# A change to a kernel

A Trainium2 kernel in Tile. Each change is traced through the code before it is run; then its result is given, and at the end why.

## The inputs

From the reference program:

~~~python
D_MODEL = 1024
BATCH = 1
SEQ = 256
DEPTH = 1
DEC_BATCH = 8
DEC_SEQ = 1
PAST_LEN = 1024
PAGE_SIZE = 128
MIX_WIDTH = D_MODEL
ATT_WIDTH = MIX_WIDTH // 2
CONV_CH = MIX_WIDTH - ATT_WIDTH
HEAD_DIM = 64
N_HEADS = ATT_WIDTH // HEAD_DIM
ROPE_DIM = HEAD_DIM // 4
ROPE_THETA = 500000.0
MOBA_BLOCK = 256
MOBA_TOPK = 3
Q_CHUNK = 32
ATT_SCALE = HEAD_DIM ** -0.5
CONV_K = 3
PROJ_WIDTH = 3 * ATT_WIDTH + 3 * CONV_CH
SPLIT_POINTS = (ATT_WIDTH, 2 * ATT_WIDTH, 3 * ATT_WIDTH,
                3 * ATT_WIDTH + CONV_CH, 3 * ATT_WIDTH + 2 * CONV_CH)
N_EXPERT_GROUPS = 4
EXPERTS_PER_GROUP = 8
N_EXPERTS = N_EXPERT_GROUPS * EXPERTS_PER_GROUP
EXPERT_TOPK = 2
EXPERT_FF = D_MODEL // 4
RMS_EPS = 1e-6
kernel_name = "hymba_moba_shortconv_hiermoe_step"
_drawn_inputs = setup_inputs
def setup_inputs(seed: int = 0) -> dict:
    key = jax.random.key(seed)
    ks = jax.random.split(key, 20)
    f32 = jnp.float32
    n_pages = PAST_LEN // PAGE_SIZE
    n_used = DEC_BATCH * n_pages
    n_phys = n_used + max(1, n_used // 4)
    page_table = jax.random.permutation(ks[0], n_phys)[:n_used].reshape(DEC_BATCH, n_pages).astype(jnp.int32)
    nrm = lambda k, shape, s: jax.random.normal(k, shape, f32) * s
    return {
        "x_prompt": nrm(ks[1], (BATCH, SEQ, D_MODEL), 1.0),
        "x_sample": nrm(ks[2], (DEC_BATCH, DEC_SEQ, D_MODEL), 1.0),
        "cache_k": nrm(ks[3], (DEPTH, n_phys, PAGE_SIZE, N_HEADS, HEAD_DIM), 1.0),
        "cache_v": nrm(ks[4], (DEPTH, n_phys, PAGE_SIZE, N_HEADS, HEAD_DIM), 1.0),
        "state_conv": nrm(ks[5], (DEPTH, DEC_BATCH, CONV_K - 1, CONV_CH), 1.0),
        "page_table": page_table,
        "g_mix": 1.0 + nrm(ks[6], (DEPTH, D_MODEL), 0.02),
        "w_in": nrm(ks[7], (DEPTH, D_MODEL, PROJ_WIDTH), D_MODEL ** -0.5),
        "conv_w": nrm(ks[8], (DEPTH, CONV_K, CONV_CH), CONV_K ** -0.5),
        "w_out": nrm(ks[9], (DEPTH, MIX_WIDTH, D_MODEL), MIX_WIDTH ** -0.5),
        "g_ffn": 1.0 + nrm(ks[10], (DEPTH, D_MODEL), 0.02),
        "w_router_group": nrm(ks[11], (DEPTH, D_MODEL, N_EXPERT_GROUPS), D_MODEL ** -0.5),
        "b_router_group": nrm(ks[12], (DEPTH, N_EXPERT_GROUPS), 0.01),
        "w_router_expert": nrm(ks[13], (DEPTH, D_MODEL, N_EXPERTS), D_MODEL ** -0.5),
        "b_router_expert": nrm(ks[14], (DEPTH, N_EXPERTS), 0.01),
        "w_gate": nrm(ks[15], (DEPTH, N_EXPERTS, D_MODEL, EXPERT_FF), D_MODEL ** -0.5),
        "w_up": nrm(ks[16], (DEPTH, N_EXPERTS, D_MODEL, EXPERT_FF), D_MODEL ** -0.5),
        "w_down": nrm(ks[17], (DEPTH, N_EXPERTS, EXPERT_FF, D_MODEL), EXPERT_FF ** -0.5),
        "g_final": 1.0 + nrm(ks[18], (D_MODEL,), 0.02),
    }
def setup_inputs(seed=0):
    import zlib
    import numpy as np
    out = dict(_drawn_inputs(seed))
    spreads = {}
    factors = {'b_router_group': 6.541, 'b_router_expert': 6.555, 'g_final': 2.904}
    for name, (base, spread) in spreads.items():
        noise = np.random.default_rng([zlib.crc32(name.encode()), seed]).standard_normal(out[name].shape)
        drawn = base * np.exp(spread * noise) if base else spread * noise
        out[name] = __import__('jax').numpy.asarray(drawn.astype(out[name].dtype))
    for name, factor in factors.items():
        out[name] = (out[name] * factor).astype(out[name].dtype)
    return out
~~~

## The kernel

This version passes the check below. Parts that the changes do not touch are left out, as marked.

~~~python
from contextlib import ExitStack
import numpy as np
import concourse.bass as bass
import concourse.tile as tile
from concourse import mybir
from concourse.bass import ds
from concourse.masks import make_causal_mask, make_identity
from concourse._compat import with_exitstack
F32 = mybir.dt.float32
F32R = mybir.dt.float32r
BF = mybir.dt.bfloat16
I32 = mybir.dt.int32
AF = mybir.ActivationFunctionType
OP = mybir.AluOpType
AX = mybir.AxisListType
D = 1024
# ... lines 17 to 23 left out
CAP = 32
NE = 32
FF = 256
RW = 4
RK = 9
WARM = 12
FILL = 4
KEEP = 12
POOLK = (2, 3, 6, 7, 8, 10, 12, 13, 15)
ORDER = """
G0 wk st1 q0a G1 n2 G2 small2 q0b qs G3 qhl k0a Q0 G4 n1 k0b G5 P0 Q1 q1a S0 P1 G6 k1a P3 P2 Q2 P4 Tq0 q1b S2
G7 sq P5 Q3 small1 k1b ks G8 mset G9 Tq1 v1a S4 P6 S3 sk vs P7 v0a S1 S6 G10 Tk1 Tk0 G11 S5 C01 G12 a0 G13 C00
Q4 v0b P9 S7 G14 P8 Q6 C11 Q5 P10 P12 S8 G15 P11 v1b a1 wr C03 C02 Q7 eC1 S9 C10 sv S11 P13 G16 eC0 G17 S10
rs0 rs1 C13 rows2 G18 C12 h00 stT h01 G19 P14 P15 G20 b0 h10 S13 eC2 S12 G21 c0 h02 eC3 S14 eh0 a2 G22 h03 h12
# ... lines 38 to 45 stand in the diff
    t = np.zeros((128, C_W), np.float32)
    p = np.arange(128)
    inv = np.float32(500000.0) ** (-np.arange(0, 16, 2, dtype=np.float32) / np.float32(16))
    for i in range(3):
        pos = (p + 128 * i if i < 2 else np.full(128, 1024)).astype(np.float32)
        ang = pos[:, None] * inv[None, :].astype(np.float32)
        c, s = np.cos(ang), np.sin(ang)
        t[:, C_ROPE + 32 * i:C_ROPE + 32 * i + 32] = np.concatenate([c, c, -s, s], 1)
# ... lines 54 to 71 left out
def hymba_step(ctx: ExitStack, tc: tile.TileContext, x_prompt, x_sample, cache_k, cache_v, state_conv,
# ... lines 73 to 76 left out
    V, S, P, T, SP = nc.vector, nc.scalar, nc.gpsimd, nc.tensor, nc.sync
    cp = ctx.enter_context(tc.tile_pool(name="consts", bufs=1))
    rp = ctx.enter_context(tc.tile_pool(name="ring", bufs=1))
    wp = ctx.enter_context(tc.tile_pool(name="work", bufs=1))
    pp = ctx.enter_context(tc.tile_pool(name="psum", bufs=1, space=bass.MemoryType.PSUM))
    PSB = {"acc": 4, "qb": 2, "ms": 2}
    def ps(name, tag="ms"):
        return pp.tile([128, 512], F32, name=name, tag=tag, bufs=PSB[tag])
    def slot(name, tag):
        return rp.tile([128, 2048], F32, name=name, tag=tag, bufs=RW if tag == "rw" else RK)
    def c2(name, shape, dt=F32):
        return wp.tile(shape, dt, name=name, tag="c2", bufs=9)
    def c4(name, shape, dt=F32):
        return wp.tile(shape, dt, name=name, tag="c4", bufs=10)
# ... lines 91 to 94 left out
    def small(name, shape, dt=F32):
        return cp.tile(shape, dt, name=name)
    NR = (128, 128, 8)
    with tc.manual_schedule():
        ident = small("ident", [128, 128])
        mhalf = small("mhalf", [128, 1])
        ones_ = small("ones_", [128, 2])
        ones = ones_[:, 0:1].to_broadcast([128, 128])
        onesb_ = small("onesb_", [128, 2], BF)
        onesb = onesb_[:, 0:1].to_broadcast([128, 128])
        cmask = small("cmask", [128, 128])
        trib = small("trib", [128, 128], BF)
        tab = small("tab", [128, C_W])
        yres = small("yres", [128, 3, D])
        xnT = c9("xnT")
        mixT = c9("mixT")
        uT = c4("uT", [128, 4, 266])
        rows = small("rows", [8, 128])
        pti = small("pti", [8, 8], I32)
        dummy = small("dummy", [128, 1])
        pgt_ = small("pgt_", [10, 144])
# ... lines 116 to 118 left out
        make_identity(nc, ident)
        P.dma_start(pti, page_table.rearrange("b g -> g b"))
        P.dma_start(pgt_, rowtable)
        P.memset(mhalf, -0.5)
        P.memset(xnT[:, :, 264:288], 0.0)
        def load_cols(n, kk, name, view, tag="rw", split=1, eng=SP):
# ... lines 125 to 136 left out
        def load_w(pn, kk, split=1, eng=SP):
            W[pn, kk] = load_cols("qkvBCh".index(pn), kk, f"w{pn}{kk}", win_v, split=split, eng=eng)
        SP.dma_start(yres[:, 0, :], xp[:, 0, :])
        SP.dma_start(yres[0:8, 2, :], x_sample.rearrange("b o d -> b (o d)"))
        load_w("q", 0, split=2)
        SP.dma_start(yres[:, 1, :], xp[:, 1, :])
        SP.dma_start(tab, table)
# ... lines 144 to 146 left out
        def sumsq(t, junk, name):
            n = NR[t]
            ss = c1(f"ss{name}", [128, 1])
            S.activation(junk, yres[:n, t, :], AF.Square, accum_out=ss[:n])
            return ss
        def rms(ss, n, name):
            V.tensor_scalar(ss[:n], ss[:n], 1.0 / D, EPS, op0=OP.mult, op1=OP.add)
            r = c1(f"rs{name}", [128, 1])
            P.tensor_tensor(r[:n], ss[:n], mhalf[:n], op=OP.pow)
            return r
        rowsT = small("rowsT", [128, 36])
# ... lines 158 to 161 left out
        def norm1_stats(t):
            xnS[t] = c4("xn", [128, D])
            ss1[t] = sumsq(t, xnS[t][:NR[t]], f"a{t}")
        def norm1_rs(t):
            rs1[t] = rms(ss1[t], NR[t], f"a{t}")
        def norm1_scale(t, act=False):
            n = NR[t]
            for hf in range(2):
                o = slice(512 * hf, 512 * hf + 512)
                if hf and act:
                    S.activation(xnS[t][:n, o], yres[:n, t, o], AF.Copy, scale=rs1[t][:n])
                    continue
                V.tensor_scalar(xnS[t][:n, o], yres[:n, t, o], rs1[t][:n], None, op0=OP.mult)
        def norm1_T(t):
            n = NR[t]
            for hf in range(2):
                pt = ps("pt")
                pv = pt.rearrange("p (c n) -> p c n", c=4)
                for c in range(4):
                    cc = 4 * hf + c
                    T.transpose(pv[:, c, 0:n], xnS[t][:n, 128 * cc:128 * cc + 128], ident[:n, :n])
                V.tensor_tensor(xnT[:, 4 * hf:4 * hf + 4, 128 * t:128 * t + n], pv[:, :, 0:n],
                                gmT[:, 4 * hf:4 * hf + 4, None].to_broadcast([128, 4, n]), op=OP.mult)
        def rope(x, t, n=128):
# ... lines 186 to 189 left out
            V.tensor_tensor(tmp[:n, :, 0:8], xv[:, :, 8:16], sinv[:, None, 0:8].to_broadcast([n, 8, 8]), op=OP.mult)
            V.tensor_tensor(tmp[:n, :, 8:16], xv[:, :, 0:8], sinv[:, None, 8:16].to_broadcast([n, 8, 8]), op=OP.mult)
            V.tensor_tensor(xv[:, :, 0:16], xv[:, :, 0:16], cosv[:, None, :].to_broadcast([n, 8, 16]), op=OP.mult)
            V.tensor_tensor(xv[:, :, 0:16], xv[:, :, 0:16], tmp[:n], op=OP.add)
# ... lines 194 to 202 left out
        kps = k_prompt.rearrange("l o (t p) h d -> p (l o t) (h d)", p=128)
        vps = v_prompt.rearrange("l o (t p) h d -> p (l o t) (h d)", p=128)
        qT = c4("qT", [128, 4, 256])
        kT = c4("kT", [128, 4, 256])
        vn = c4("vn", [128, 2, 512])
        kn = c4("kn", [128, 2, 512])
        Sd = small("Sd", [128, 8, 8, 8])
        samp, part = {}, {}
        def part_evac(pn, acc):
            part[pn] = c2(f"part{pn}", [128, 512])
            S.copy(part[pn], acc)
            if pn != "v":
                rope(part[pn], 2)
        def samp_sum(pn):
            sm = ps("sm")
            T.matmul(sm[0:8], lhsT=sel8, rhs=part[pn], start=True, stop=True)
            samp[pn] = c2(f"samp{pn}", [8, 512])
            S.copy(samp[pn], sm[0:8])
        def nat_evac(pn, t, acc):
            nat = c2("qn", [128, 512]) if pn == "q" else (vn if pn == "v" else kn)[:, t, :]
            S.copy(nat, acc)
# ... lines 224 to 226 left out
        def nat_T(pn, t, nat):
            dst = qT if pn == "q" else kT
            pt = ps("pt")
            pv = pt.rearrange("p (c n) -> p c n", c=4)
            for c in range(4):
                T.transpose(pv[:, c, :], nat[:, 128 * c:128 * c + 128], ident)
            S.copy(dst[:, :, 128 * t:128 * t + 128], pv)
        def keep_warm(n):
            w = ps("warm")
            for _ in range(n):
                T.matmul(w[:, 0:128], lhsT=ident, rhs=ident, start=True, stop=True)
# ... lines 238 to 242 left out
        T.transpose(pr[:, 0:8], rows, ident[0:8, 0:8])
        V.tensor_copy(rowsT[:, 0:8], pr[:, 0:8])
        norm1_T(0)
        P.tensor_copy(pgt_[0:8, 128:144].rearrange("g (b h) -> g b h", b=8), pti[:, :, None].to_broadcast([8, 8, 2]))
        pidx = ps("pidx", "qb")
        T.matmul(pidx[:, 0:16], lhsT=pgt_[:, 0:128], rhs=pgt_[:, 128:144], start=True, stop=True)
        idx = small("idx", [128, 8, 2], I32)
# ... lines 250 to 252 left out
        def gather(src, b, hh, name):
            t = slot(name, "rk")
            P.indirect_dma_start(out=t, out_offset=None, in_=src,
                                 in_offset=bass.IndirectOffsetOnAxis(ap=idx[:, b, hh:hh + 1], axis=0))
            return t.rearrange("p (i n) -> p i n", i=4)
        steps = {}
        def step(name):
            def put(f):
                steps[name] = f
                return f
            return put
        accs, nats, kslots, vslots, qbs, mks, Pd, pvs = {}, {}, {}, {}, {}, {}, {}, {}
        selr = small("selr", [128, 8], F32R)
        strip = small("strip", [128, 64])
        L = small("L", [128, 3, 36])
        ind5 = small("ind5", [5, 128])
        wr = small("wr", [128, 8, 36])
        biasb = small("biasb", [128, 36])
        gffT = small("gffT", [128, 8])
        stT = small("stT", [128, 4, 8, 2])
        rows2 = small("rows2", [28, 128])
        m5 = small("m5", [64, 5])
        pen = small("pen", [64, 5])
        psf = small("psf", [128, 64])
        st, wrt = {}, {}
# ... lines 278 to 286 left out
                    wo[n, kk] = load_cols(n, kk, f"wo{n}{kk}", wout_v)
        @step("mset")
        def _():
            P.memset(ones_, 1.0)
            P.memset(onesb_, 1.0)
            P.memset(mixT[:, :, 264:288], 0.0)
            P.memset(uT[:, :, 0:2], 0.0)
            P.memset(strip, 0.0)
            P.memset(strip[:, 31:32], 1.0)
            P.memset(L, 0.0)
            P.tensor_copy(ind5.rearrange("p (n k) -> p n k", n=4), ident[0:5, 0:4, None].to_broadcast([5, 4, 32]))
            make_causal_mask(nc, cmask, NEG)
            P.memset(trib, 1.0)
            P.affine_select(out=trib, in_=trib, compare_op=OP.is_gt, fill=0.0, base=0, pattern=[[1, 128]],
                            channel_multiplier=-1)
        @step("small1")
        def _():
            st[0] = c2("st", [16, 512])
            P.dma_start(st[0], state_conv.rearrange("o b k c -> (o b k) c"))
            P.dma_start(rows2[0:12], conv_w.rearrange("o k (c p) -> (o k c) p", p=128))
            P.dma_start(rows2[12:20], g_ffn.rearrange("o (c p) -> (o c) p", p=128))
            P.dma_start(rows2[20:28], g_final.rearrange("(c p) -> c p", p=128))
            P.dma_start(conv_sample[0, :, 0, :], state_conv[0, :, 1, :])
        @step("small2")
        def _():
            wrt[0] = c2("wrt", [128, 288])
            P.dma_start(wrt[0][:, 0:32].rearrange("p (c g) -> p c g", c=8), w_rg.rearrange("o (c p) g -> p (o c) g", p=128))
            P.dma_start(wrt[0][:, 32:288].rearrange("p (c g) -> p c g", c=8),
                        w_re.rearrange("o (c p) g -> p (o c) g", p=128))
            P.dma_start(biasb[:, 0:4], b_rg.to_broadcast([128, 4]))
            P.dma_start(biasb[:, 4:36], b_re.to_broadcast([128, 32]))
            P.dma_start(gffT, g_ffn.rearrange("o (p c) -> (o p) c", c=8))
        @step("wr")
        def _():
            P.tensor_copy(wr[:, :, 0:4], wrt[0][:, 0:32].rearrange("p (c g) -> p c g", c=8))
            P.tensor_copy(wr[:, :, 4:36], wrt[0][:, 32:288].rearrange("p (c g) -> p c g", c=8))
        @step("rows2")
        def _():
            pr2 = ps("pr2")
            T.transpose(pr2[:, 0:28], rows2, ident[0:28, 0:28])
# ... lines 327 to 342 left out
        def nat_b(pn, t):
            acc = accs.pop((pn, t))
# ... lines 345 to 353 left out
                steps[f"{pn}{t}a"] = lambda pn=pn, t=t: nat_a(pn, t)
                steps[f"{pn}{t}b"] = lambda pn=pn, t=t: nat_b(pn, t)
                if pn != "v":
                    steps[f"T{pn}{t}"] = lambda pn=pn, t=t: nat_T(pn, t, nats[pn, t])
            steps[f"{pn}s"] = lambda pn=pn: quads(pn)
            steps[f"s{pn}"] = lambda pn=pn: samp_sum(pn)
        @step("kvs")
        def _():
            S.dma_start(k_sample.rearrange("l b o h d -> (l b o) (h d)"), samp["k"])
            S.dma_start(v_sample.rearrange("l b o h d -> (l b o) (h d)"), samp["v"])
        qhl = []
        @step("qhl")
        def _():
            V.tensor_copy(selr, sel8)
            qhi = c2("qhi", [128, 512], F32R)
            qlo = c2("qlo", [128, 512], F32R)
            S.copy(qhi, part["q"])
            V.tensor_tensor(qlo, part["q"], qhi.bitcast(F32), op=OP.subtract)
            qhl.extend([qhi, qlo])
        def next_gather(i):
# ... lines 374 to 377 left out
        def q_rows(b):
            qbs[b] = ps("qb", "qb")
            for j in range(2):
                T.matmul(qbs[b], lhsT=selr[:, b:b + 1].to_broadcast([128, 128]), rhs=qhl[j], start=j == 0,
                         stop=j == 1)
        def k_prod(i):
            b = i // 2
            if i in POOLK:
                qv = c2("qv", [128, 512])
                S.copy(qv, qbs[b])
                P.tensor_tensor(kslots[i], kslots[i], qv[:, None, :].to_broadcast([128, 4, 512]), op=OP.mult)
            else:
                V.tensor_tensor(kslots[i], kslots[i], qbs[b][:, None, :].to_broadcast([128, 4, 512]), op=OP.mult)
        def k_sum(i):
            b, hh = i // 2, i % 2
            V.tensor_reduce(Sd[:, b, 4 * hh:4 * hh + 4, :].rearrange("p i h -> p (i h)"),
                            kslots[i].rearrange("p i (h d) -> p (i h) d", h=8), axis=AX.X, op=OP.add)
        for i in range(32):
            steps[f"G{i}"] = lambda i=i: next_gather(i)
        for i in range(16):
            steps[f"P{i}"] = lambda i=i: k_prod(i)
# ... lines 399 to 402 left out
        def att_a(hp):
            sc = [ps("sc0"), ps("sc1")]
            pn_ = c4("pn", [128, 2, 384])
# ... lines 406 to 412 left out
            for s in range(2):
                V.tensor_tensor(pn_[:, s, 0:384].rearrange("p (a k) -> p a k", a=3)[:, 0:3:2],
                                sc[s][:, 0:384].rearrange("p (a k) -> p a k", a=3)[:, 0:3:2],
                                cmask[:, None, :].to_broadcast([128, 2, 128]), op=OP.add)
                S.copy(pn_[:, s, 128:256], sc[s][:, 128:256])
# ... lines 418 to 427 left out
        def att_r(hp):
            pn_, sm = pnS[hp], smS.pop(hp)
# ... lines 430 to 433 left out
        def att_b(hp):
            pn_ = pnS.pop(hp)
            pT = c4("pT", [128, 2, 384])
            pTS[hp] = pT
            for s in range(2):
                tp = ps("tp")
                for c in range(3):
                    T.transpose(tp[:, 128 * c:128 * c + 128], pn_[:, s, 128 * c:128 * c + 128], ident)
                S.copy(pT[:, s, :], tp[:, 0:384])
        def att_c(hp):
            pT = pTS.pop(hp)
            po = ps("po")
            for s in range(2):
                o = po[64 * s:64 * s + 64]
                vc = lambda t: vn[:, t, 64 * (2 * hp + s):64 * (2 * hp + s) + 64]
# ... lines 449 to 451 left out
            S.copy(mixT[:, hp, 0:256], po[:, 0:256])
# ... lines 453 to 457 left out
        def evac_C(m, acc):
            S.copy(mixT[:, 4 + m, 0:264], acc[:, 0:264])
        def evac_h(m, acc):
            V.tensor_tensor(uT[:, m, 2:266], acc[:, 0:264], mixT[:, 4 + m, 0:264], op=OP.mult)
        def conv(m):
            o = mixT[:, 4 + m, 0:256]
            V.tensor_scalar(o, uT[:, m, 0:256], cw[:, 0, m:m + 1], None, op0=OP.mult)
            V.scalar_tensor_tensor(o, uT[:, m, 1:257], cw[:, 1, m:m + 1], o, op0=OP.mult, op1=OP.add)
            V.scalar_tensor_tensor(o, uT[:, m, 2:258], cw[:, 2, m:m + 1], o, op0=OP.mult, op1=OP.add)
        def evac_B(m, acc):
            V.tensor_tensor(mixT[:, 4 + m, 0:264], acc[:, 0:264], mixT[:, 4 + m, 0:264], op=OP.mult)
        def conv_samples():
            ctmp = small("ctmp", [128, 4, 8])
            cvs = mixT[:, 4:8, 256:264]
            wb = lambda k: cw[:, k, :, None].to_broadcast([128, 4, 8])
            V.tensor_tensor(cvs, stT[:, :, :, 0], wb(0), op=OP.mult)
            V.tensor_tensor(ctmp, stT[:, :, :, 1], wb(1), op=OP.mult)
            V.tensor_tensor(cvs, cvs, ctmp, op=OP.add)
            V.tensor_tensor(ctmp, uT[:, :, 258:266], wb(2), op=OP.mult)
            V.tensor_tensor(cvs, cvs, ctmp, op=OP.add)
        def conv_out():
            pu = ps("pu")
            for m in range(4):
                T.transpose(pu[0:10, 128 * m:128 * m + 128], uT[:, m, 256:266], ident)
            ulast = c2("ulast", [10, 512])
            S.copy(ulast, pu[0:10])
            S.dma_start(conv_prompt.rearrange("l o k c -> (l o k) c"), ulast[0:2])
            S.dma_start(conv_sample[0, :, 1, :], ulast[2:10])
        def st_T():
            pst = ps("pst")
            for m in range(4):
                T.transpose(pst[:, 16 * m:16 * m + 16], st[0][:, 128 * m:128 * m + 128], ident[0:16, 0:16])
# ... lines 490 to 516 left out
        def _():
            for g in range(2):
                pvs[g] = c4("Pp", [128, 4, 8, 32])
                P.memset(pvs[g], 0.0)
        @step("self")
        def _():
            qk = c2("qk", [8, 512])
            V.tensor_tensor(qk, samp["q"], samp["k"], op=OP.mult)
            sself = c1("sself", [8, 8])
            V.tensor_reduce(sself, qk.rearrange("p (h d) -> p h d", h=8), axis=AX.X, op=OP.add)
            sexp = c1("sexp", [8, 8, 8])
            V.tensor_tensor(sexp, sself[:, None, :].to_broadcast([8, 8, 8]),
                            sel8[0:8, :, None].to_broadcast([8, 8, 8]), op=OP.mult)
# ... lines 530 to 534 left out
        def _():
            V.tensor_reduce(b8(ssum), sv_, axis=AX.X, op=OP.add)
            V.tensor_reduce(b8(smax), sv_, axis=AX.X, op=OP.max)
        @step("D1")
        def _():
            pg_ = ps("pg", "qb")
            pgx = ps("pgx", "qb")
            T.transpose(pg_[0:64, 0:128], ssum, ident)
            T.transpose(pgx[0:64, 0:128], smax, ident)
            gt = c1("gt", [64, 4])
            V.tensor_reduce(gt, pg_[0:64, 0:128].rearrange("p (n k) -> p n k", n=4), axis=AX.X, op=OP.add)
            V.tensor_reduce(m5[:, 0:4], pgx[0:64, 0:128].rearrange("p (n k) -> p n k", n=4), axis=AX.X, op=OP.max)
            mn = c1("mn", [64, 1])
            V.tensor_reduce(mn, gt, axis=AX.X, op=OP.min)
            eqw = c1("eqw", [64, 4])
            V.scalar_tensor_tensor(eqw, gt, mn, tab[0:64, C_WT:C_WT + 4], op0=OP.is_equal, op1=OP.mult)
# ... lines 551 to 553 left out
            V.tensor_tensor(m5[:, 0:4], m5[:, 0:4], pen[:, 0:4], op=OP.add)
            V.tensor_reduce(mn, m5, axis=AX.X, op=OP.max)
            V.tensor_scalar(pen, pen, mn, None, op0=OP.subtract)
        @step("D2")
        def _():
            pb = ps("pb", "qb")
            T.transpose(pb[0:5, 0:64], pen, ident[0:64, 0:64])
            V.tensor_copy(bT, pb[0:5, 0:64])
        @step("D3")
        def _():
            pbb = ps("pbb", "qb")
            T.matmul(pbb[:, 0:64], lhsT=ind5, rhs=bT, start=True, stop=True)
            T.matmul(pbb[:, 64:128], lhsT=ident[0:5, 4:5].to_broadcast([5, 128]), rhs=bT, start=True, stop=True)
            V.tensor_tensor(Sd, Sd, bc(pbb[:, 0:64]), op=OP.add)
# ... lines 568 to 570 left out
        def _():
            V.tensor_reduce(b8(ssum), sv_, axis=AX.X, op=OP.add)
        @step("D5")
        def _():
            pd = ps("pd", "qb")
            T.matmul(pd[:, 0:64], lhsT=ones, rhs=ssum, start=True, stop=True)
            rden = c1("rden", [128, 64])
            V.tensor_tensor(rden, pd[:, 0:64], psf, op=OP.add)
# ... lines 579 to 583 left out
        def pv_mm(b):
            if b == 0:
                Pd["pa"] = ps("pa")
            po = ps("pov", "qb")
# ... lines 588 to 593 left out
            mks[b] = c2("mk", [128, 512])
            V.tensor_tensor(mks[b].rearrange("p (h d) -> p h d", h=8), po.rearrange("p (h d) -> p h d", h=8),
                            sel8[:, :, None].to_broadcast([128, 8, 64]), op=OP.mult)
        def pv_sum(b):
            j = b % 4
            T.matmul(Pd["pa"][32 * j:32 * j + 32], lhsT=strip[:, 31 - b:63 - b], rhs=mks.pop(b),
# ... lines 600 to 602 left out
        steps["X0"] = lambda: [pv_sum(b) for b in range(4)]
        steps["X1"] = lambda: [pv_sum(b) for b in range(4, 8)]
        @step("pe")
        def _():
            psd = c1("psd", [8, 8, 8])
            V.tensor_tensor(psd, b8(psf[0:8]), sel8[0:8, :, None].to_broadcast([8, 8, 8]), op=OP.mult)
            ps8 = c1("ps8", [8, 8])
            V.tensor_reduce(ps8, psd.rearrange("p b h -> p h b"), axis=AX.X, op=OP.add)
            aself = c2("aself", [8, 512])
            V.tensor_tensor(aself.rearrange("p (h d) -> p h d", h=8), samp["v"].rearrange("p (h d) -> p h d", h=8),
                            ps8[:, :, None].to_broadcast([8, 8, 64]), op=OP.mult)
            attq = c2("attq", [128, 512])
            S.copy(attq, Pd["pa"])
            V.tensor_tensor(attq[0:8], attq[0:8], aself, op=OP.add)
            Pd["attq"] = attq
        @step("as")
        def _():
            pat = ps("pat", "qb")
# ... lines 621 to 624 left out
        def out_mm(t, n, kk):
# ... lines 626 to 631 left out
            if kk == 1:
                yv = yres[:, t, 512 * n:512 * n + 512]
                V.tensor_tensor(yv, yv, po, op=OP.add)
        yq = {}
        def out_quad(n):
            po = ps("py", "acc")
            for kk in range(2):
                mm_quad(po, mixT, wo[n, kk], kk)
            yq[n] = c2("yq", [128, 512])
            S.copy(yq[n], po)
        def out_sum(n):
            po2 = ps("py2", "acc")
            T.matmul(po2[0:8], lhsT=sel8, rhs=yq[n], start=True, stop=True)
            yv = yres[0:8, 2, 512 * n:512 * n + 512]
            V.tensor_tensor(yv, yv, po2[0:8], op=OP.add)
        for n in range(2):
            for t in range(2):
                for kk in range(2):
                    steps[f"o{t}{n}{kk}"] = lambda t=t, n=n, kk=kk: out_mm(t, n, kk)
            steps[f"z{n}"] = lambda n=n: out_quad(n)
# ... lines 652 to 666 stand in the diff
            for c in range(4):
                T.transpose(pv_[:, c, 0:n], y[:, 128 * c:128 * c + 128], ident[:n, :n])
            x = xh[t][:, 4 * hf:4 * hf + 4, 0:n]
            V.tensor_tensor(x, pv_[:, :, 0:n], gfT[:, 4 * hf:4 * hf + 4, None].to_broadcast([128, 4, n]), op=OP.mult)
        def norm2_log(t, hf):
            n = NR[t]
            if hf == 0:
                PL[t] = ps("pl", "acc")
            for c in range(4 * hf, 4 * hf + 4):
                T.matmul(PL[t][:n, 0:36], lhsT=xh[t][:, c, 0:n], rhs=wr[:, c, :], start=c == 0, stop=c == 7)
        def norm2_rs(t):
            n = NR[t]
            r = c1(f"rs{t}", [128, 1])
            rs2[t] = small(f"rsb{t}", [128, 1])
            V.tensor_tensor(r[:n], ss2[t][:n, 0:1], ss2[t][:n, 1:2], op=OP.add)
            V.tensor_scalar(r[:n], r[:n], 1.0 / D, EPS, op0=OP.mult, op1=OP.add)
            P.tensor_tensor(rs2[t][:n], r[:n], mhalf[:n], op=OP.pow)
        def norm2_L(t):
            n = NR[t]
            V.scalar_tensor_tensor(L[:n, POS[t], :], PL.pop(t)[:n, 0:36], rs2[t][:n], biasb[:n], op0=OP.mult,
                                   op1=OP.add)
        def norm2_hn(t):
# ... lines 689 to 694 stand in the diff
                steps[f"l{t}{hf}"] = lambda t=t, hf=hf: norm2_log(t, hf)
# ... lines 696 to 701 stand in the diff
        w4, w8 = tab[:, C_W4:C_W4 + 4], tab[:, C_W8:C_W8 + 8]
        class Cols:
            def __init__(self, name, n):
                self.t, self.i = small(name, [128, n]), 0
            def __call__(self, n):
                self.i += n
                return self.t[:, self.i - n:self.i]
        RS = [Cols(f"rcols{t}", 80) for t in range(3)]
        def route(t):
            tl, n = RS[t], POS[t]
            def top(src, k, wts, name):
# ... lines 713 to 720 left out
            V.scalar_tensor_tensor(l4, eg[:, :, None].to_broadcast([128, 4, 8]), mg,
                                   L[:, n, 4:36].rearrange("p (g e) -> p g e", g=4), op0=OP.is_equal, op1=OP.mult)
            V.tensor_reduce(l8, l4.rearrange("p g e -> p e g"), axis=AX.X, op=OP.add)
            yield
            e1, f1, m1 = top(l8, 8, w8, "1")
            oh1, oh2, a8 = tl(8), tl(8), tl(8)
            V.tensor_scalar(oh1, f1, m1, None, op0=OP.is_equal)
            V.scalar_tensor_tensor(l8, oh1, NEG, l8, op0=OP.mult, op1=OP.add)
            yield
            e2, f2, m2 = top(l8, 8, w8, "2")
            V.scalar_tensor_tensor(a8, f2, m2, oh1, op0=OP.is_equal, op1=OP.add)
            V.scalar_tensor_tensor(A[:, n].rearrange("p (g e) -> p g e", g=4),
                                   eg[:, :, None].to_broadcast([128, 4, 8]), mg,
                                   a8[:, None, :].to_broadcast([128, 4, 8]), op0=OP.is_equal, op1=OP.mult)
            yield
            V.tensor_scalar(oh2, f2, m2, None, op0=OP.is_equal)
            V.tensor_scalar(ohg, eg, mg, None, op0=OP.is_equal)
            el, w1, w2, pg = tl(4), tl(1), tl(1), tl(1)
            V.tensor_scalar(el, lg, gm, None, op0=OP.subtract)
            V.tensor_tensor(w2, e2, e1, op=OP.subtract)
# ... lines 741 to 744 left out
            V.tensor_scalar(w1, w2, 1.0, None, op0=OP.add)
# ... lines 746 to 748 left out
            V.tensor_scalar(oh1, oh1, w1, None, op0=OP.mult)
            V.scalar_tensor_tensor(oh1, oh2, w2, oh1, op0=OP.mult, op1=OP.add)
            V.tensor_tensor(G[:, n].rearrange("p (g e) -> p g e", g=4), oh1[:, None, :].to_broadcast([128, 4, 8]),
                            ohg[:, :, None].to_broadcast([128, 4, 8]), op=OP.mult)
            yield
        def rank(t):
            prk = ps("prk", "acc")
            n, w = POS[t], prk[:, 0:32]
            for k in range(n):
                r = NR[ORD[k]]
                T.matmul(w, lhsT=onesb[0:r, :], rhs=A[0:r, k, :], start=k == 0, stop=False)
            T.matmul(w, lhsT=trib, rhs=A[:, n, :], start=n == 0, stop=True)
            V.scalar_tensor_tensor(rka[:, n], w, 1.0, A[:, n], op0=OP.add, op1=OP.mult)
        G = small("G", [128, 3, 32])
        fl = lambda x, t, n: x[:n, POS[t]].rearrange("p j s -> p (j s)")
# ... lines 764 to 791 stand in the diff
            for c in range(4):
                cc = 20 + 4 * n + c
                T.matmul(pf[:, 128 * c:128 * c + 128], lhsT=ident[0:28, cc:cc + 1].to_broadcast([28, 128]), rhs=rows2,
                         start=True, stop=True)
            S.copy(gfin[:, 512 * n:512 * n + 512], pf)
        routes = [route(t) for t in range(3)]
        for t in range(3):
            for k in "abcde":
                steps[f"r{k}{t}"] = lambda t=t: next(routes[t])
# ... lines 801 to 809 stand in the diff
            steps.pop(name)()
        assert not steps, steps
        wg_v = w_gate.rearrange("o e (p c) f -> (o e) p (c f)", c=8)
        wu_v = w_up.rearrange("o e (p c) f -> (o e) p (c f)", c=8)
        wd_v = w_down.rearrange("o e (p c) n -> (o e) p (c n)", c=2)
        LAST = NE // 4 - 1
        PIECES = ((0, 512), (512, 768), (768, 1024))
# ... lines 817 to 822 left out
        def load_halves(src, name, tag):
            lo, hi = c4(name + "l", [128, 1024]), ring(name + "h", tag)
            SP.dma_start(lo, src[:, 0:1024])
            SP.dma_start(hi[:, 1024:2048], src[:, 1024:2048])
            return lo, hi
        for grp in range(NE // 4):
            for lst, view, nm in ((gw, wg_v, "g"), (uw, wu_v, "u"), (dw, wd_v, "d")):
                for j in range(4):
# ... lines 831 to 834 left out
                    if grp < LAST or nm == "g":
                        SP.dma_start(lst[grp, j], view[4 * grp + j])
        for a, b in ((0, 1024), (1024, 2048)):
            for j in range(4):
                SP.dma_start(uw[LAST, j][:, a:b], wu_v[NE - 4 + j][:, a:b])
        for a, b in PIECES:
            for j in range(4):
                piece = lambda x: x.rearrange("p (c n) -> p c n", c=2)[:, :, a:b]
                SP.dma_start(piece(dw[LAST, j]), piece(wd_v[NE - 4 + j]))
# ... lines 844 to 854 stand in the diff
            pgs = ps("pgs")
            for t in range(3):
                n = NR[t]
                T.matmul(pgs[:, 0:1], lhsT=fl(PGw, t, n), rhs=ones_[:n, 0:1], start=t == 0, stop=t == 2)
            GS[grp] = wp.tile([128, 1], F32, name="gsl", tag="gsl", bufs=2)
            S.copy(GS[grp], pgs[:, 0:1])
        def mm_exp(dst, wts, grp):
            xg = XG[grp]
# ... lines 863 to 870 left out
        mci = small("mci", [1, 1], I32)
        yp = y_prompt.rearrange("o (t p) d -> p (o t) d", p=128)
        ysm = y_sample.rearrange("b o d -> b (o d)")
        def down(grp, hT, a, b, py=None, js=range(4)):
# ... lines 875 to 883 left out
        def gated(grp, py, w):
            Y = c4("Y", [128, 2, 512], F32R)
            S.activation(Y[:, 0, 0:w], py[:, 0:w], AF.Copy, scale=GS[grp])
            V.scalar_tensor_tensor(Y[:, 1, 0:w], py[:, 0:w], GS[grp], Y[:, 0, 0:w].bitcast(F32), op0=OP.mult,
                                   op1=OP.subtract)
            return Y
        def combine(grp, Y, w, pzs, start=True, more=False):
            for i in range(2):
                for t, pz in pzs.items():
                    T.matmul(pz, lhsT=PTS[grp][:, 128 * t:128 * t + NR[t]], rhs=Y[:, i, 0:w], start=start and i == 0,
                             stop=i == 1, skip_group_check=more)
        FIN = (0, 1, 2)
        PZ, yo = {}, {}
        ROOT = D ** -0.5
        ssc = c1("ssc", [128, 3, 4])
        P.memset(ssc, 0.0)
        def before(t, tag):
            PZ[t] = ps("pzl", tag)
            T.matmul(PZ[t][:NR[t]], lhsT=ident[:NR[t], :NR[t]], rhs=yres[:NR[t], t, 512:1024], start=True, stop=False)
        def pzl(k, t):
            return PZ[t][:NR[t], PIECES[k][0] - 512:PIECES[k][1] - 512]
        def square(k, t, src, eng=S):
            junk = c2("junk", [128, 512])[:NR[t], 0:PIECES[k][1] - PIECES[k][0]]
            if eng is V:
                V.scalar_tensor_tensor(junk, src, 1.0 / D, src, op0=OP.mult, op1=OP.mult,
                                       accum_out=ssc[:NR[t], t, k:k + 1])
            else:
                S.activation(junk, src, AF.Square, scale=ROOT, accum_out=ssc[:NR[t], t, k:k + 1])
        for grp in range(NE // 4):
            pgt, pup = ps("pgt", "acc"), ps("pup", "acc")
            mm_exp(pgt, gw, grp)
            sh = c2("sh", [128, 2, 256])
# ... lines 916 to 918 left out
            if grp == LAST:
                before(0, "acc")
                before(1, "acc")
                before(2, "qb")
# ... lines 923 to 928 left out
                onehot(grp + 1)
                gather_x(grp + 1)
            if grp == 1:
                pc = ps("pc")
                T.matmul(pc[0:32, 0:32], lhsT=onesb[:, 0:32], rhs=A[:, 0, :], start=True, stop=False)
                T.matmul(pc[0:32, 0:32], lhsT=onesb[0:8, 0:32], rhs=A[0:8, 1, :], start=False, stop=False)
                T.matmul(pc[0:32, 0:32], lhsT=onesb[:, 0:32], rhs=A[:, 2, :], start=False, stop=True)
                mc = c1("mc", [1, 1])
                V.tensor_reduce(mc, pc[0:1, 0:32], axis=AX.X, op=OP.max)
                V.tensor_copy(mci, mc)
                for n in range(2):
                    last_weight(n)
            pht = ps("pht")
            for c in range(2):
                T.transpose(pht[:, 128 * c:128 * c + 128], hh_[:, c, :], ident)
            hT = c2("hT", [128, 2, 128])
# ... lines 945 to 950 stand in the diff
                for t in ORD:
                    m = NR[t]
                    pz = ps("pz", ("ms", "qb")[k % 2])
                    k += 1
                    combine(grp, Ys[n], 512, {t: pz[:m]})
                    yv = yres[:m, t, 512 * n:512 * n + 512]
                    V.tensor_tensor(yv, yv, pz[:m], op=OP.add)
        SP.dma_start(kps, kn.rearrange("p t c -> p t c"))
        SP.dma_start(vps, vn)
        yo01 = slot("yo01", "rk").rearrange("p (t d) -> p t d", t=2)
        yo2 = slot("yo2", "rk")
        for t in FIN:
            yo[t] = yo01[:, t, :] if t < 2 else yo2[:, 0:D]
        sums = c1("sums", [128, 3])
        (a0, b0), (a1, b1), (a2, b2) = PIECES
        pys, pz0 = [down(LAST, hT, a0, b0)], {}
        Y = gated(LAST, pys[0], b0 - a0)
        for t in FIN:
            pz0[t] = ps("pz", ("ms", "qb")[t % 2])[:NR[t]]
        pys.append(down(LAST, hT, a1, b1, None, (0, 1)))
        combine(LAST, Y, b0 - a0, pz0)
        down(LAST, hT, a1, b1, pys[1], (2, 3))
        for t in FIN:
            if t == 2:
                Y = gated(LAST, pys[1], b1 - a1)
            yv = yres[:NR[t], t, a0:b0]
            V.tensor_tensor(yv, yv, pz0[t], op=OP.add)
            P.tensor_tensor(yo[t][:NR[t], a0:b0], yv, gfin[:NR[t], a0:b0], op=OP.mult)
        for t in (0, 1):
            square(0, t, yres[:NR[t], t, a0:b0], V if t == 1 else S)
        combine(LAST, Y, b1 - a1, {t: pzl(1, t) for t in FIN}, False)
        pys.append(down(LAST, hT, a2, b2))
        for t in FIN:
            square(1, t, pzl(1, t))
        Y = gated(LAST, pys[2], b2 - a2)
        square(0, 2, yres[:NR[2], 2, a0:b0], V)
        combine(LAST, Y, b2 - a2, {t: pzl(2, t) for t in FIN}, False, True)
        V.scalar_tensor_tensor(sums, ssc[:, :, 0], EPS, ssc[:, :, 1], op0=OP.add, op1=OP.add)
# ... lines 989 to 993 left out
        for t in FIN:
            m = NR[t]
            V.tensor_tensor(rsc[:m, 0, t:t + 1], ssc[:m, t, 2:3], sums[:m, t:t + 1], op=OP.add)
            P.tensor_tensor(rsc[:m, 1, t:t + 1], rsc[:m, 0, t:t + 1], mhalf[:m], op=OP.pow)
        rf = [rsc[:, 1, t:t + 1] for t in FIN]
        for t in FIN:
            m = NR[t]
            y = yo[t][:m]
            S.activation(y[:, a0:b0], y[:, a0:b0], AF.Copy, scale=rf[t][:m])
            V.scalar_tensor_tensor(y[:, a1:b2], PZ[t][:m], rf[t][:m], gfin[:m, a1:b2], op0=OP.mult, op1=OP.mult)
            SP.dma_start(out_rows(t)[:, a0:b0], y[:, a0:b0])
            SP.dma_start(out_rows(t)[:, a1:b2], y[:, a1:b2])
        for t in FIN:
            V.tensor_copy(yres[:NR[t], t, a1:b2], PZ[t][:NR[t]])
    flag = nc.values_load(mci[0:1, 0:1], min_val=0, max_val=264)
    with tc.If(flag > CAP):
        hnT2 = c9("hnT2")
# ... lines 1011 to 1021 stand in the diff
        gov = go.rearrange("p t e -> p (t e)")
        V.tensor_scalar(gov, rka.rearrange("p t e -> p (t e)"), float(CAP) + 0.5, None, op0=OP.is_gt)
        V.tensor_tensor(gov, gov, G.rearrange("p t e -> p (t e)"), op=OP.mult)
        cnt = small("cnt", [128, 1])
        V.memset(cnt, 1.0)
        with tc.For_i(0, NE, 1) as e:
            ws = [slot("fg", "rk"), slot("fu", "rk"), slot("fd", "rk")]
            for dstt, view in zip(ws, (wg_v, wu_v, wd_v)):
                SP.dma_start(dstt, view[ds(e, 1)].rearrange("o p n -> (o p) n"))
            oh = c1("foh", [128, 32])
            V.tensor_scalar(oh, iota, cnt, None, op0=OP.is_equal)
            gsel = c2("fgs", [128, 3, 32])
            V.tensor_tensor(gsel, go, oh[:, None, :].to_broadcast([128, 3, 32]), op=OP.mult)
            gc = c1("fgc", [128, 3])
            V.tensor_reduce(gc, gsel, axis=AX.X, op=OP.add)
            V.tensor_scalar(cnt, cnt, 1.0, None, op0=OP.add)
            for t in range(3):
                m = 128 if t < 2 else 32
                n = NR[t]
# ... lines 1041 to 1045 left out
                sh = c2("sh", [128, 2, 256])
# ... lines 1047 to 1049 left out
                V.scalar_tensor_tensor(hh_[:n].rearrange("s c p -> s p c"),
                                       pup[:n, 0:256].rearrange("s (p c) -> s p c", c=2),
                                       gc[:n, POS[t]:POS[t] + 1],
                                       sg[:n].rearrange("s (p c) -> s p c", c=2), op0=OP.mult, op1=OP.mult)
                pht = ps("pht")
                for c in range(2):
                    T.transpose(pht[:, 128 * c:128 * c + n], hh_[:n, c, :], ident[:n, :n])
                hT = c2("hT", [128, 2, 128])
                for c in range(2):
                    V.tensor_copy(hT[:, c, 0:n], pht[:, 128 * c:128 * c + n])
                for nn in range(2):
# ... lines 1061 to 1065 left out
                    yv = yres[:n, t, 512 * nn:512 * nn + 512]
                    V.tensor_tensor(yv, yv, py[:n], op=OP.add)
        for t in range(3):
            n = NR[t]
            o = c4("yf", [128, D])
            r = rms(sumsq(t, o[:n], f"d{t}"), n, f"d{t}")
            V.scalar_tensor_tensor(o[:n], yres[:n, t, :], r[:n], gfin[:n], op0=OP.mult, op1=OP.mult)
            SP.dma_start(out_rows(t), o[:n])
# ... lines 1074 to 1094 left out
~~~

## The check

Each version is built for the chip and then run in the instruction-level simulator with its race detector on. The run must end, and the outputs must be finite and agree with the reference within bounds. A version can fail by a data race, a semaphore race, a deadlock, NaN or inf, wrong values, a read of memory that it has not written, or a refusal by the build. The simulator fills memory that was never written with NaN and refuses most reads of bytes that still belong to an earlier tile. Tile gives a tile its slot at its first write; tiles of one tag take their slots in the order in which the code first writes them, while other ready work may be reordered; a deadlock over slots is found when the kernel is built. The race detector takes semaphore waits and drains, with what follows from them, as order. Queue order serves between TensorE's matmuls and transposes, except in the row-tile case below; on another engine it does not order a compute instruction's write after an earlier compute instruction's read, whatever the distance. It also counts as data races, when nothing orders them, two engines on one PSUM bank and 32-partition quadrant, reads included; two matmuls from different row tiles of one tiling mode into one bank and quadrant; and two Pool instructions in which different Q7 cores both read or both write the same 16 partitions, the cores being counted from each operand's start partition. A wait on an engine's compute instruction covers its earlier compute instructions. Most reads of SBUF or PSUM bytes last written under another tensor's name are refused, padding included.

## Change 1, to the kernel above

~~~diff
--- before.py
+++ after.py
@@ -38,8 +38,8 @@
 S15 h13 h11 G23 rs2 eh2 G24 B01 D0 self D1 Pp b1 B11 D2 a3 D3 eh1 eh3 B02 D4 rs3 c1 B00 B03 cv3 B12 cv1 cs D5
 cv2 b3 B10 b2 V3 cv0 V0 c2 c3 V2 V1 B13 eB1 G25 o010 kvs o000 eB3 G26 eB0 G27 G28 G29 o110 G30 V5 eB2 X0 V4
 o001 V6 H00 G31 o011 V7 H01 X1 pe l00 o100 R0 l01 L0 ra0 rb0 rc0 o101 as rk0 N0 co rd0 z0 z1 y0 oh0 H10 y1 H20
-g01 H21 l20 R2 re0 l21 L2 ra2 rb2 o111 l10 N2 rc2 H11 R1 g00 rk2 oh2 N1 rd2 l11 L1 ra1 rb1 rc1 g20 warm0 g21
-warm1 rk1 oh1 re2 g10 g11 ge0 ge1 rd1 re1
+O0 H21 l20 R2 g00 re0 l21 L2 ra2 rb2 o111 l10 N2 rc2 H11 O2 R1 g01 rk2 oh2 N1 rd2 l11 L1 ra1 rb1 rc1 g20 warm0 g21
+warm1 rk1 oh1 O1 g10h g11h re2 g10l gr0 g11l gr1 gt0 gt1 rd1 re1
 """
 C_ROPE, C_SEL, C_IOTA, C_W4, C_W8, C_WT, C_W = 0, 96, 104, 136, 140, 148, 152
 def _table():
@@ -652,15 +652,16 @@
             steps[f"y{n}"] = lambda n=n: out_sum(n)
         POS = {0: 0, 2: 1, 1: 2}
         ORD = (0, 2, 1)
-        hn, rs2, ss2, xh, PL = {}, {}, {}, {}, {}
+        hn, hlo, rs2, ss2, xh, PL = {}, {}, {}, {}, {}, {}
         def norm2_half(t, hf):
             n = NR[t]
             if hf == 0:
-                hn[t] = c4(f"hn{t}", [128, 8, 128])
+                hn[t] = c4(f"hn{t}", [128, 8, 128], F32R)
+                hlo[t] = c4(f"hlo{t}", [128, 8, 128], F32R)
                 ss2[t] = c1(f"ssb{t}", [128, 2])
                 xh[t] = c4("xh", [128, 8, 128])
             y = yres[:n, t, 512 * hf:512 * hf + 512]
-            S.activation(hn[t][:n, 4 * hf:4 * hf + 4, :].rearrange("t c p -> t (c p)"), y, AF.Square,
+            S.activation(hlo[t][:n, 4 * hf:4 * hf + 4, :].rearrange("t c p -> t (c p)"), y, AF.Square,
                          accum_out=ss2[t][:n, hf:hf + 1])
             pt = ps("pt")
             pv_ = pt.rearrange("p (c n) -> p c n", c=4)
@@ -689,6 +690,10 @@
             n = NR[t]
             S.activation(hn[t][:n].rearrange("t c p -> t p c"), yres[:n, t, :].rearrange("t (p c) -> t p c", c=8),
                          AF.Copy, scale=rs2[t][:n])
+        def norm2_lo(t):
+            n = NR[t]
+            V.scalar_tensor_tensor(hlo[t][:n], yres[:n, t, :].rearrange("t (p c) -> t c p", c=8), rs2[t][:n],
+                                   hn[t][:n].bitcast(F32), op0=OP.mult, op1=OP.subtract)
         for t in range(3):
             for hf in range(2):
                 steps[f"H{t}{hf}"] = lambda t=t, hf=hf: norm2_half(t, hf)
@@ -696,6 +701,7 @@
             steps[f"R{t}"] = lambda t=t: norm2_rs(t)
             steps[f"L{t}"] = lambda t=t: norm2_L(t)
             steps[f"N{t}"] = lambda t=t: norm2_hn(t)
+            steps[f"O{t}"] = lambda t=t: norm2_lo(t)
         A = small("A", [128, 3, 32], BF)
         rka = small("rka", [128, 3, 32])
         RT = {}
@@ -764,28 +770,37 @@
         PgS, XG, PTS, GS, PX = {}, {}, {}, {}, {}
         def onehot(grp, lo=0, n=3):
             if lo == 0:
-                PgS[grp] = c2("Pg", [128, 3, 4, 32])
+                PgS[grp] = c2("Pg", [128, 3, 4, 32], F32R)
             iota_b = bass.AP(tensor=iota.tensor, offset=iota.offset, ap=[iota.ap[0], [0, n], [0, 4], [1, 32]])
             V.tensor_tensor(PgS[grp][:, lo:lo + n],
                             rka[:, lo:lo + n, 4 * grp:4 * grp + 4, None].to_broadcast([128, n, 4, 32]), iota_b,
                             op=OP.is_equal)
-        def gather_mm(grp, hf, tiles):
+        def gather_mm(grp, hf, tiles, lows=(0, 1)):
             if (grp, hf) not in PX:
-                PX[grp, hf] = ps("px", "qb").rearrange("p (c s) -> p c s", c=4)
-            for c in range(4):
-                for t in tiles:
-                    n = NR[t]
-                    T.matmul(PX[grp, hf][:, c, :], lhsT=hn[t][:n, 4 * hf + c, :], rhs=fl(PgS[grp], t, n),
-                             start=c == 0 and t == 0, stop=c == 3 and t == 1, skip_group_check=True)
-        def gather_evac(grp, hf):
+                PX[grp, hf] = ps("px", "qb")
+            for t in tiles:
+                n = NR[t]
+                for low in lows:
+                    T.matmul(PX[grp, hf], lhsT=fl(PgS[grp], t, n),
+                             rhs=(hn, hlo)[low][t][:n, 4 * hf:4 * hf + 4, :].rearrange("t c p -> t (c p)"),
+                             start=t == 0 and low == 0, stop=t == 1 and low == 1)
+        XR = {}
+        def gather_rows(grp, hf):
+            if hf == 0:
+                XR[grp] = c4("xr", [128, 8, 128])
+            S.copy(XR[grp][:, 4 * hf:4 * hf + 4, :].rearrange("s c p -> s (c p)"), PX.pop((grp, hf)))
+        def gather_T(grp, hf):
             if hf == 0:
                 XG[grp] = c4("xg", [128, 8, 128])
-            V.tensor_tensor(XG[grp][:, 4 * hf:4 * hf + 4, :], PX.pop((grp, hf)),
+            pt = ps("pxt").rearrange("p (c s) -> p c s", c=4)
+            for c in range(4):
+                T.transpose(pt[:, c, :], XR[grp][:, 4 * hf + c, :], ident)
+            V.tensor_tensor(XG[grp][:, 4 * hf:4 * hf + 4, :], pt,
                             gffT[:, 4 * hf:4 * hf + 4, None].to_broadcast([128, 4, 128]), op=OP.mult)
         def gather_x(grp):
             for hf in range(2):
                 gather_mm(grp, hf, ORD)
-                gather_evac(grp, hf)
+                gather_rows(grp, hf)
         gfin = c4("gfin", [128, D])
         def last_weight(n):
             pf = ps("pf", "acc")
@@ -801,9 +816,13 @@
             steps[f"rk{t}"] = lambda t=t: rank(t)
             steps[f"oh{t}"] = lambda t=t: onehot(0, POS[t], 1)
             for hf in range(2):
-                steps[f"g{t}{hf}"] = lambda t=t, hf=hf: gather_mm(0, hf, (t,))
+                if t != 1:
+                    steps[f"g{t}{hf}"] = lambda t=t, hf=hf: gather_mm(0, hf, (t,))
         for hf in range(2):
-            steps[f"ge{hf}"] = lambda hf=hf: gather_evac(0, hf)
+            for low in range(2):
+                steps[f"g1{hf}" + "hl"[low]] = lambda hf=hf, low=low: gather_mm(0, hf, (1,), (low,))
+            steps[f"gr{hf}"] = lambda hf=hf: gather_rows(0, hf)
+            steps[f"gt{hf}"] = lambda hf=hf: gather_T(0, hf)
         for i in range(2):
             steps[f"warm{i}"] = lambda: keep_warm(FILL)
         for name in ORDER.split():
@@ -844,11 +863,11 @@
         def slot_maps(grp):
             Pg = PgS.pop(grp)
             PGw = c2("PGw", [128, 3, 4, 32])
-            P.tensor_tensor(PGw, Pg, G[:, :, 4 * grp:4 * grp + 4, None].to_broadcast([128, 3, 4, 32]), op=OP.mult)
+            P.tensor_tensor(PGw, Pg.bitcast(F32), G[:, :, 4 * grp:4 * grp + 4, None].to_broadcast([128, 3, 4, 32]), op=OP.mult)
             ppt = ps("ppt")
             for t in range(3):
                 n = NR[t]
-                T.transpose(ppt[:, 128 * t:128 * t + n], fl(Pg, t, n), ident[:n, :n])
+                T.transpose(ppt[:, 128 * t:128 * t + n], fl(Pg, t, n).bitcast(F32), ident[:n, :n])
             PT = c2("PT", [128, 264], F32R)
             PTS[grp] = PT
             S.copy(PT, ppt[:, 0:264])
@@ -945,6 +964,8 @@
             V.tensor_copy(hT, pht[:, 0:256].rearrange("p (c s) -> p c s", c=2))
             if grp == LAST:
                 break
+            for hf in range(2):
+                gather_T(grp + 1, hf)
             Ys = [gated(grp, down(grp, hT, 512 * n, 512 * n + 512), 512) for n in range(2)]
             k = 0
             for n in range(2):
@@ -1011,11 +1032,13 @@
         V.memset(hnT2[:, :, 264:288], 0.0)
         for t in range(3):
             n = NR[t]
+            hs = c4("hs", [128, 8, 128])
+            V.tensor_tensor(hs[:n], hn[t][:n].bitcast(F32), hlo[t][:n].bitcast(F32), op=OP.add)
             for hf in range(2):
                 pt = ps("pt")
                 pv_ = pt.rearrange("p (c n) -> p c n", c=4)
                 for c in range(4):
-                    T.transpose(pv_[:, c, 0:n], hn[t][:n, 4 * hf + c, :], ident[:n, :n])
+                    T.transpose(pv_[:, c, 0:n], hs[:n, 4 * hf + c, :], ident[:n, :n])
                 V.tensor_tensor(hnT2[:, 4 * hf:4 * hf + 4, 128 * t:128 * t + n], pv_[:, :, 0:n],
                                 gffT[:, 4 * hf:4 * hf + 4, None].to_broadcast([128, 4, n]), op=OP.mult)
         go = c2("go", [128, 3, 32])
~~~

### Trace

1. The hunks, in order.
- ORDER: `ge0 ge1` and `g10 g11` go. `O0 O2 O1`, `g10h g11h g10l g11l`, `gr0 gr1` and `gt0 gt1` come in; `g00` and `g01` move later.
- `norm2_half`: `hn` becomes F32R; a new `hlo[t]`, tag c4, [128,8,128] F32R, takes the Square junk.
- `norm2_lo`: V writes `hlo` as x·rs minus `hn`.
- `steps["O.."]` is registered.
- `onehot`: `Pg` becomes F32R. `gather_mm` now uses `Pg` as lhsT and 512 columns of `hn` or `hlo` as rhs, into one qb bank per half.
- `gather_rows` writes the new c4 tile `xr`; `gather_T` transposes through `pxt` (ms) into `xg` (c4).
- The step registrations follow the new names.
- `slot_maps` uses `Pg.bitcast(F32)`.
- The group loop calls `gather_T(grp + 1, hf)` after `hT`.
- The fallback gets `hs`, c4, the sum of `hn` and `hlo`.

2. ORDER against the steps. Registered for t=0 and t=2: `g00 g01 g20 g21`; for t=1: `g10h g10l g11h g11l`; also `gr0 gr1 gt0 gt1` and `O0 O1 O2`. ORDER has `O0`, `g00`, `O2`, `g01`, `g20`, `g21`, `O1`, `g10h`, `g11h`, `g10l`, `gr0`, `g11l`, `gr1`, `gt0`, `gt1`. Each name appears once, so `assert not steps` is met by the changed names.

3. Is `hlo` written before the gathers read it? `N0` writes `hn[0]` and `O0` writes `hlo[0]`, before `g00`. `N2` precedes `g20`, but `O2` stands before `N2` in ORDER ("o111 l10 N2 rc2 H11 O2"): checked, `N2` comes first. `N1` precedes `O1`, and `O1` precedes `g10h`. For t=2 only 8 rows are written, and `[:n]` reads 8 rows. `oh0`, `oh2` and `oh1` precede their reads. This closes.

4. The accumulation group. For half 0 the matmuls are t=0 low 0 (start), t=0 low 1, t=2 low 0 and 1, t=1 low 0, then t=1 low 1 (stop). Start is given once per bank, over 128 output partitions and 512 columns, which is one 2 KiB bank as the Trainium skill's PSUM page requires. The two halves sit in two qb slots, so neither start clears the other's bits. `gr0` comes after `g10l`, which is half 0's stop. `gr1` comes after `g11l`. This closes.

5. Operand legality. `hn`, `hlo` and `Pg` are written by S or V with F32R outputs and are F32R on both sides of the matmul. `Pg` is bitcast for Pool's multiply and for the transpose with an F32 identity. `XR` is F32, as is `ident`. `gather_T` reads one PSUM input and one SBUF input on V. Pool touches only SBUF. In `norm2_lo`, `yres` is viewed "t (p c) -> t c p", the same permutation `hn` has. The Square junk is fully replaced. `gffT` is loaded as (o p) c, so chunk c, partition p matches. This closes on values.

6. The c4 pool: `wp.tile(shape, dt, name=name, tag="c4", bufs=10)` is unchanged. Which c4 tiles live long?
- `vn` and `kn`: last read by `SP.dma_start(kps, kn...)` and `SP.dma_start(vps, vn)`, written after the group loop and after every weight load on SP. 2.
- `hn[0..2]`: read by every gather up to group 7 and by the fallback. 3.
- `hlo[0..2]`: the same, through `gather_mm` and `hs`. 3, new.
- `gfin`: first written by `last_weight` at `grp == 1`, read to the end. 1.
So 8 slots are held from the end of routing and 9 from group 1. Before the change these were 5 and 6.

7. Routing end and group 0. `gr0` writes XR0 (9), `gt0` writes XG0 (10). `gt1` retires XR0. In group 0, `mm_exp` reads XG0, and `gather_x(1)` writes XR1. `gather_T(1)` writes XG1 once XG0 is done. XR1 then retires, leaving 9 held. `Ys = [gated(...) for n in range(2)]` makes Y0 (10) and Y1. Y1 must wait for `combine` of Y0. Those combines are TensorE work that does not need Y1, with three pz banks over ms and qb, so a scheduler that runs engines apart can pass.

8. Group 1. XG1 is spent by both `mm_exp` calls. `gather_x(2)` writes XR2 (9) and `gfin` takes the tenth slot. Can XG2 get one? XR2's only readers are the eight transposes in `gather_T`, into two ms banks, so they could all run before the first write of XG2, and XG2 could then take XR2's slot. Counted so, the pool is full: 9 long-lived tiles plus XG2.

9. Then Y0 of group 1. `S.activation(Y[:, 0, 0:w], ...)` needs an eleventh slot. Who can free one? XG2 is released by `mm_exp(pgt, gw, 2)` and the `pup` one, written after group 1's `combine` on TensorE, and `combine` waits for Y0. `hn` and `hlo` are needed by `gather_x(3)` and later. `gfin` is needed at the end. `kn` and `vn` are released by the two SP stores, behind all weight loads, whose later tiles wait for the rings that groups 2 to 6 must consume. In written order each candidate waits on Y0.

10. Could reordering save it? If the build lifted the ready `kps` and `vps` stores ahead of blocked weight loads, 7 would be held, and XG2, Y0 and Y1 would exactly fill 10. It could also lift `mm_exp` of group 2 over the combine. The body is under `tc.manual_schedule()` with an explicit ORDER, which points to the written order on each queue; the printed lines do not define how strictly. `load_halves` also takes c4 tiles (`lo`), and its calls are among the left-out lines; they could only add pressure.

11. The count against the passing code: 6 long-lived tiles plus XG, Y0 and Y1 is 9, within 10, so it agrees with bufs=10. The new count is 9 plus 3, or 12 with the same bufs.

12. The fallback: `hs` with `hn`, `hlo` and `gfin` is 8 slots, no trouble. `hs[:n]` is written before its transposes.

13. Weighing: values, PSUM groups and reads close. The c4 pool does not: three added long-lived `hlo` tiles leave one slot for XG and Y together from group 1, and Y0 waits on XG2's release, which waits on Y0. The forecast is a slot deadlock found at build, with doubt only as to reordering under the manual schedule.

Verdict before the run: it deadlocks (chance of passing: 24 in 100).

### Result

The version deadlocked.

~~~text
DeadlockException: Deadlock detected!
Tile Y_1790 (needed by I-1791, InstActivation from kernel.py::905) is waiting for a slot of tag 'c4' of pool 'work' (bufs=10); all of that tag's slots are held by g13l_1482, hlo0_1111, hlo1_1255, hlo2_1269, hn0_1110, hn1_1254, hn2_1268, kn_108, vn_107, xg_1768.
Tile g23_1508 (needed by I-1509, InstDMACopy from kernel.py::855) is waiting for a slot of tag 'rw' of pool 'ring' (bufs=4); all of that tag's slots are held by g10_1476, g11_1478, g21_1504, g22_1506.
If the tiles on a line above must be live at the same time, raise bufs= for their tag or give some of them another tag.
  line 1114, in kernel: with tile.TileContext(nc) as tc:
~~~

## Trying a fix

Steps 9 and 10 found it, one group early: three `hlo` tiles fill c4's ten slots, `g13l_1482` standing where step 9 has `gfin`. `Y_1790` waits behind `xg_1768`; `g23_1508` waits in rw. Two slots are needed; storing `kn_108` and `vn_107` in `kvs` supplies them without more memory.

~~~diff
--- before.py
+++ after.py
@@ -362,4 +362,6 @@
             S.dma_start(k_sample.rearrange("l b o h d -> (l b o) (h d)"), samp["k"])
             S.dma_start(v_sample.rearrange("l b o h d -> (l b o) (h d)"), samp["v"])
+            S.dma_start(kps, kn.rearrange("p t c -> p t c"))
+            S.dma_start(vps, vn)
         qhl = []
         @step("qhl")
@@ -977,6 +979,4 @@
                     yv = yres[:m, t, 512 * n:512 * n + 512]
                     V.tensor_tensor(yv, yv, pz[:m], op=OP.add)
-        SP.dma_start(kps, kn.rearrange("p t c -> p t c"))
-        SP.dma_start(vps, vn)
         yo01 = slot("yo01", "rk").rearrange("p (t d) -> p t d", t=2)
         yo2 = slot("yo2", "rk")
~~~

With `kn` and `vn` gone, six `hn` and `hlo` tiles plus `g13l`, later `gfin`, hold seven slots. XG and two Y tiles make exactly ten; XR with XG makes nine. The last group needs at most seven plus three Y tiles. `kvs` stands after `c3`, so both sources are complete. The risk is the absent margin, should a left-out line hold another c4 tile, or a PSUM wait or a value fault that the deadlock hid. Chance of passing: 81 in 100.

The patched version passed the check.

The run confirms that storing `kn` and `vn` in `kvs` ends the slot deadlock; the patched version was not run on a chip. The patch cures the fault for the check and keeps the whole change. It gives up holding the stores behind the weight loads. "Two slots are needed" is not proven, since `Y1` may be able to wait for `combine` of `Y0`. "One group early" means that the stall precedes step 9's group. Each store could also follow its tile's writers directly.

## Why change 1 failed

A tile's first write needs a free slot of its tag, and a slot does not count if its release itself waits for that write, directly or through other tiles and queues. A release that is only written behind the write can still count when it is on another engine's queue, which can run ahead: the transposes of the second half on TensorE, which release `xr`, are written behind the first write of `xg`. Here the release of `xg` stands behind `combine` on TensorE, which needs `Y`, and the stores of `kn` and `vn` stand behind weight loads such as `g23_1508`, which wait for group 1 to use its weights. Before the change five long-lived tiles, the prefetched half, XG and two Y tiles made nine in group 0, within `bufs=10`. Two stores written after all weight loads did no harm while that room remained.

On a chip. The build stops while the instructions are being ordered, so no program exists and nothing reaches a chip.

The trace in hindsight. The forecast was right. Step 6's eight long-lived tiles and the release argument of step 9 decided it, but the stall was placed one group late. Step 7, "makes Y0 (10)", is false: `g13l` also holds a slot, so 8 + `g13l` + `xg` is already 10 and group 0's `Y` is the eleventh; the same step's "leaving 9 held" is short by that tile too. Steps 9 and 13 therefore misplace the stall: `gfin` is not among the holders, and the waited-for `xg` is likely group 1's, not "XG2". Step 11's totals of 9 and 12 hold in group 0 too, with `g13l` in the place of `gfin`. Step 3's "`O2` stands before `N2`" is false, as that step itself corrects. Step 1's "`g00` and `g01` move later" is false for `g00`: it stood after `R1` and now stands after `R2`, which is earlier; only `g01` moves later. Step 10 was right that the left-out `load_halves` calls could only add pressure, but it did not count them. Its doubt about reordering was a guess: no reordering saved the build. Its count with both stores issued early, 7 held and three more to fill 10, agrees with the patched version, which passed.

To carry over. When a change adds long-lived tiles to a shared tag, count every user of that tag, prefetched weight halves included, at the first loop trip. Then check whether each holder's release itself waits, directly or through a queue or another tag, for the tile that needs the slot.
